# A change to a kernel

A Trainium2 kernel in raw Bass. Each change is traced through the code before it is run; then its result is given, and at the end why.

## The inputs

From the reference program:

~~~python
D_MODEL = 2048
BATCH = 1
SEQ = 256
DEPTH = 2
CHUNK = 64
Q_BLOCK = 128
ROPE_THETA = 10000.0
EPS = 1e-6
NEG = -1e30
D_MIX = D_MODEL
D_FF = 4 * D_MODEL
A_HEADS = 4
A_DQK = D_MIX // 16
A_DV = 2 * A_DQK
A_WIDTH = A_HEADS * A_DV
B_GROUPS = 4
B_CH = D_MIX // 16
B_WIDTH = B_GROUPS * B_CH
B_BLOCK = 128
C_HEADS = 4
C_DH = D_MIX // 16
C_WIDTH = C_HEADS * C_DH
IDX_HEADS = 8
IDX_DH = D_MIX // 32
TOPK_MAX = 256
IN_SIZES = (
    A_HEADS * 2 * A_DQK,
    A_HEADS * 2 * A_DQK,
    A_HEADS * A_DV,
    B_WIDTH,
    B_WIDTH,
    C_WIDTH,
    C_WIDTH,
    C_WIDTH,
    IDX_HEADS * IDX_DH,
    IDX_DH,
    IDX_HEADS,
)
N_IN = sum(IN_SIZES)
kernel_name = "hybrid_diffattn_gmlp_dsa_trunk"
_drawn_inputs = setup_inputs
def setup_inputs(seed: int = 0) -> dict:
    key = jax.random.key(seed)
    ks = jax.random.split(key, 17)
    def nrm(k, shape, s):
        return jax.random.normal(k, shape, jnp.float32) * s
    L = DEPTH
    return {
        "x": nrm(ks[0], (BATCH, SEQ, D_MODEL), 1.0),
        "c": nrm(ks[1], (BATCH, D_MODEL), 1.0),
        "w_mod": nrm(ks[2], (L, D_MODEL, 6 * D_MODEL), 0.5 * D_MODEL ** -0.5),
        "b_mod": nrm(ks[3], (L, 6 * D_MODEL), 0.01),
        "w_in": nrm(ks[4], (L, D_MODEL, N_IN), D_MODEL ** -0.5),
        "w_out": nrm(ks[5], (L, D_MIX, D_MODEL), D_MIX ** -0.5),
        "a_qnorm": 1.0 + nrm(ks[6], (L, A_DQK), 0.05),
        "a_knorm": 1.0 + nrm(ks[7], (L, A_DQK), 0.05),
        "a_lambda": nrm(ks[8], (L, 4, A_DQK), 0.1),
        "a_subln": 1.0 + nrm(ks[9], (L, A_DV), 0.05),
        "b_vnorm": 1.0 + nrm(ks[10], (L, B_WIDTH), 0.05),
        "b_ws": nrm(ks[11], (L, B_GROUPS, B_BLOCK, B_BLOCK), B_BLOCK ** -0.5),
        "b_bias": 1.0 + nrm(ks[12], (L, B_GROUPS, B_BLOCK), 0.1),
        "c_qnorm": 1.0 + nrm(ks[13], (L, C_DH), 0.05),
        "c_knorm": 1.0 + nrm(ks[14], (L, C_DH), 0.05),
        "w_ff1": nrm(ks[15], (L, D_MODEL, D_FF), D_MODEL ** -0.5),
        "w_ff2": nrm(ks[16], (L, D_FF, D_MODEL), D_FF ** -0.5),
    }
def setup_inputs(seed=0):
    import zlib
    import numpy as np
    out = dict(_drawn_inputs(seed))
    spreads = {}
    factors = {'a_qnorm': 8.0,
     'a_knorm': 8.0,
     'a_subln': 4.952,
     'b_vnorm': 8.0,
     'b_bias': 3.747,
     'c_qnorm': 8.0,
     'c_knorm': 8.0}
    for name, (base, spread) in spreads.items():
        noise = np.random.default_rng([zlib.crc32(name.encode()), seed]).standard_normal(out[name].shape)
        drawn = base * np.exp(spread * noise) if base else spread * noise
        out[name] = __import__('jax').numpy.asarray(drawn.astype(out[name].dtype))
    for name, factor in factors.items():
        out[name] = (out[name] * factor).astype(out[name].dtype)
    return out
~~~

## The kernel

This version passes the check below. Parts that the changes do not touch are left out, as marked.

~~~python
import math
from contextlib import ExitStack
import numpy as np
import concourse.bass as bass
from concourse import mybir
F32 = mybir.dt.float32
F32R = mybir.dt.float32r
I32 = mybir.dt.int32
ACT = mybir.ActivationFunctionType
ALU = mybir.AluOpType
AX = mybir.AxisListType
P = 128
D = 2048
S = 256
T = S // P
KT = D // P
DEPTH = 2
D_FF = 4 * D
CHUNK = 64
EPS = 1e-6
NEG = -1e30
TAKEN = -3e38
TOPK = S // 4
DH = 128
IDX_HEADS, IDX_DH = 8, 64
N = 512
UNIT_KT = 2
UNITS = KT // UNIT_KT
RAW_SLOTS, SPLIT_SLOTS, MOD_SLOTS = 4, 2, 4
MODW = 1024
HALF_TILES = KT
QK_SCALE = DH ** -0.5
IDX_SCALE = IDX_HEADS ** -0.5 * IDX_DH ** -0.5
GELU_A, GELU_B = 0.044715, math.sqrt(2.0 / math.pi)
IN_CHUNKS = {
# ... lines 36 to 39 left out
IN_NAMES = list(IN_CHUNKS)
N_IN_CHUNKS = len(IN_NAMES)
N_OUT_CHUNKS = D // N
UP = D // N
ROUNDS = D_FF // D
IN_UNITS = N_IN_CHUNKS * UNITS
STRAIGHT_UNITS = IN_UNITS + N_OUT_CHUNKS * UNITS
ROUND_UNITS = 2 * UP * UNITS
LAYER_UNITS = STRAIGHT_UNITS + ROUNDS * ROUND_UNITS
LAYER_CHUNKS = LAYER_UNITS // UNITS
LAYER_ACT_CHUNKS = N_IN_CHUNKS + ROUNDS * UP
LAYER_DVE_CHUNKS = N_OUT_CHUNKS + ROUNDS * UP
# ... lines 52 to 62 left out
OUT_UNITS = _out_units()
SH1, SC1, G1, SH2, SC2, G2 = range(6)
def mod_plan(l):
    params = [G1, SH2, SC2, G2] if l == 0 else [SC2, G2]
    return [(p, h, UNITS + (2 * i + h) * HALF_TILES) for i, p in enumerate(params) for h in (0, 1)]
ROUND_PARAMS = [SH1, SC1, G1, SH2]
HALVES_BEFORE = [4, 4 + len(mod_plan(0)) + 2 * ROUNDS]
ROPED = ["ck", "cq", "ak0", "aq0", "ak1", "aq1"]
def evac_at(name):
    return IN_NAMES.index(name) * UNITS + UNITS + 1
GROUPS = {"C": 46, "A0": 67, "A1": 91}
def _steps():
# ... lines 75 to 103 left out
    pe += [("z_B", 106), ("T_xB", 110)]
    pe += [("gb_0", 44), ("gb_1", 45)]
    dve += [("g_0", 46), ("g_1", 47)]
    return [[x for x in sorted(s, key=lambda x: x[1])] for s in (pe, act, dve)]
PE_SIDE, ACT_SIDE, DVE_SIDE = _steps()
def build_trunk(nc, x, c, w_mod, b_mod, w_in, w_out, a_qnorm, a_knorm, a_lambda, a_subln, b_vnorm,
                b_ws, b_bias, c_qnorm, c_knorm, w_ff1, w_ff2, rope, out):
    ctx = ExitStack()
    def sb(name, shape, dt=F32):
        return ctx.enter_context(nc.sbuf_tensor(name, shape, dt))
    def ps(name, shape):
        return ctx.enter_context(nc.psum_tensor(name, shape, F32))
    def sem(name):
        return ctx.enter_context(nc.semaphore(name))
    with ctx:
        x_sb = sb("x_sb", [P, T, D])
# ... lines 120 to 126 left out
        raw_mod = sb("raw_mod", [P, MOD_SLOTS, MODW])
        mod_acc = sb("mod_acc", [P, 2, MODW])
        gate = sb("gate", [P, D])
        stage = sb("stage", [P, 4, T * N])
        keys = sb("keys", [P, 4, S])
        queries = sb("queries", [P, 4, S])
        values = sb("values", [P, T, N])
        scores = sb("scores", [P, 4, S])
        probs_t = sb("probs_t", [P, 8, P])
        mask = sb("mask", [P, T, S])
        idx_keys = sb("idx_keys", [P, 2, S])
        square = sb("square", [P, N])
        ident = sb("ident", [P, P])
        ones = sb("ones", [P, 1])
        rope_sb = sb("rope_sb", [P, T, 2 * DH + 2 * IDX_DH])
# ... lines 142 to 145 left out
        qk_gain = sb("qk_gain", [P, 4, DH])
        sub_gain = sb("sub_gain", [P, 2 * DH])
        v_gain = sb("v_gain", [P, N])
        ws_raw = sb("ws_raw", [P, 4, P])
        ws_t = sb("ws_t", [P, 4, P])
        bias_raw = sb("bias_raw", [4, P])
        bias_t = sb("bias_t", [P, 4])
# ... lines 153 to 173 left out
        main = [ps(f"main{i}", [P, T, N]) for i in range(2)]
        aux = [ps(f"aux{i}", [P, T * N]) for i in range(2)]
        raw_loaded = [sem(f"raw_loaded{i}") for i in range(RAW_SLOTS)]
        hi_ready, lo_ready, unit_used = sem("hi_ready"), sem("lo_ready"), sem("unit_used")
        mod_loaded = [sem(f"mod_loaded{i}") for i in range(MOD_SLOTS)]
        mod_used, mod_reduced, mod_ready = sem("mod_used"), sem("mod_reduced"), sem("mod_ready")
        main_free_act, main_free_dve = sem("main_free_act"), sem("main_free_dve")
# ... lines 181 to 189 left out
        gated, x_ready = sem("gated"), sem("x_ready")
# ... lines 191 to 196 left out
        def step_value(steps, name):
            return [s for s, _ in steps].index(name) + 1
        def after_pe(eng, l, name):
            eng.wait_ge(pe_step[l], step_value(PE_SIDE, name))
        def after_act(eng, l, name):
            eng.wait_ge(act_step[l], step_value(ACT_SIDE, name))
        def after_dve(eng, l, name):
            eng.wait_ge(dve_step[l], step_value(DVE_SIDE, name))
        def mod_halves(l):
            return {u0 + i: (HALVES_BEFORE[l] + n, p, h, i)
                    for n, (p, h, u0) in enumerate(mod_plan(l)) for i in range(HALF_TILES)}
        def round_tile_at(i):
            return 2 + (i * 15) // 8
        ROUND_TILES = {round_tile_at(i): i for i in range(2 * HALF_TILES)}
        aux_of = {}
        block = ctx.enter_context(nc.Block())
        @block.tensor
        def _(pe):
            held = [None, None]
            taken = [0]
            def take_aux(key, free):
                n = taken[0] % 2
                taken[0] += 1
# ... lines 220 to 224 left out
            def act_frees(l, name):
                return act_step[l], step_value(ACT_SIDE, name)
            def dve_frees(l, name):
                return dve_step[l], step_value(DVE_SIDE, name)
            def products(slot, left_hi, left_lo, kt0, first, last, bank, width=N):
                for s in range(UNIT_KT):
                    kt = kt0 + s
                    for t in range(T):
# ... lines 233 to 239 left out
                        ins = nc.tensor.matmul(acc, lo, w_hi[:, slot, s, 0:width], start=False, stop=end)
                ins.then_inc(unit_used, 1)
            def transposes(dst, src):
                for t in range(T):
                    blocks = src(t).rearrange("p (b c) -> p b c", c=P)
                    for b in range(blocks.shape[1]):
                        at = b * S + t * P
                        ins = nc.tensor.transpose(dst[:, at:at + P], blocks[:, b, :], ident[:])
                return ins
            def mod_reduce(half, param, h, done):
                l = 0 if half < HALVES_BEFORE[0] + len(mod_plan(0)) else 1
                dst = take_aux(("mod", half), (mod_ready, half + 1))
# ... lines 252 to 359 left out
            def norm(nn):
                for g in range(4):
                    dst = take_aux(("norm", nn, g), (norm_h, 4 * nn + g + 1))
                    pe.wait_ge(norm_x, 4 * nn + g + 1)
                    transposes(dst, lambda t: stage[:, g % 2, t * N:(t + 1) * N]).then_inc(norm_t, 1)
            def ff_round(l, q, base, k_end):
                r0 = l * ROUNDS * UP + UP * q
                for k in range(2, k_end):
                    n = base + k
                    up = k % ROUND_UNITS < UP * UNITS
                    j = k // UNITS
                    pe.wait_ge(lo_ready, n + 1)
                    if k % UNITS == 0:
                        c2 = j - 2
                        if j % 8 in (0, 1, 6, 7):
                            pe.wait_ge(main_free_dve, l * LAYER_DVE_CHUNKS + N_OUT_CHUNKS + UP * q
                                       + (j - 2 - UP if j >= 6 else j - 2) + 1)
                        else:
                            pe.wait_ge(main_free_act, l * LAYER_ACT_CHUNKS + N_IN_CHUNKS + UP * q + c2 + 1)
                    if not up and k % UNITS in (0, 2, 4, 6) and j == UP:
                        pe.wait_ge(hidden_lo, r0 + (k % UNITS) // 2 + 1)
                    left = (act_hi, act_lo) if up else (mid_hi, mid_lo)
                    products(k % SPLIT_SLOTS, left[0], left[1], UNIT_KT * (k % UNITS), k % UNITS == 0,
                             k % UNITS == UNITS - 1, (l * LAYER_CHUNKS + N_IN_CHUNKS + N_OUT_CHUNKS + j) % 2)
                    if k % UNITS == 1 and 1 <= j <= UP:
                        i = j - 1
                        if l == 0:
                            free = (mod_ready, round_half(q) - 1 + i) if i < 2 else (hidden_lo, r0 + i - 1)
                        else:
                            free = (hidden_lo, r0 + i - 1)
                        pe.wait_ge(*free)
                        pe.wait_ge(hidden_ready, r0 + i + 1)
                        transposes(aux[(aux0 + i) % 2],
                                   lambda t: stage[:, 0, t * N:(t + 1) * N]).then_inc(hidden_t, 1)
                    if l == 0 and k == 36:
                        round_reduce(q, 0, r0)
                    if l == 0 and k == 62:
                        round_reduce(q, 1, r0)
            def round_half(q):
                return HALVES_BEFORE[0] + len(mod_plan(0)) + 2 * q
            def round_reduce(q, h, r0):
                pe.wait_ge(hidden_lo, r0 + 3 + h)
                pe.wait_ge(mod_used, HALF_TILES * (round_half(q) + h + 1))
                dst, cols = aux[(aux0 + h) % 2], MODW // P
                nc.tensor.matmul(dst[:, 0:cols], b_mod_sb[:, 1, :],
                                 ident[0:96, bass.ds(q * KT + h * cols, cols)], start=True, stop=False)
                for j in range(cols):
                    ins = nc.tensor.matmul(dst[:, j:j + 1], mod_acc[:, h, j * P:(j + 1) * P], ones[:],
                                           start=False, stop=(j == cols - 1))
                ins.then_inc(mod_reduced, 1)
            def g1_halves(l):
                return HALVES_BEFORE[0] + 2 if l == 0 else HALVES_BEFORE[0] + len(mod_plan(0)) + 6
# ... lines 412 to 419 left out
            for l in range(DEPTH):
# ... lines 421 to 462 left out
                for k in (0, 1):
                    pe.wait_ge(lo_ready, base + k + 1)
                    if k == 0:
                        pe.wait_ge(norm_split, 4 * (2 * l + 1) + 1)
                        pe.wait_ge(main_free_dve, l * LAYER_DVE_CHUNKS + N_OUT_CHUNKS - 1)
                    products(k, act_hi, act_lo, UNIT_KT * k, k == 0, False,
                             (l * LAYER_CHUNKS + N_IN_CHUNKS + N_OUT_CHUNKS) % 2)
                for i in (0, 1):
                    dst = take_aux(("gb2", l, i), (gate2_ready, 2 * l + i + 1))
                    if i == 0:
                        pe.wait_ge(mod_ready, HALVES_BEFORE[l] + len(mod_plan(l)))
                    gate_rows(G2, i, dst).then_inc(gate_sum, 1)
                pe.wait_ge(norm_split, 4 * (2 * l + 2))
# ... lines 476 to 486 left out
        def _(act):
            links = [0]
            def link(ins):
                links[0] += 1
                ins.then_inc(act_link, 1)
                act.wait_ge(act_link, links[0])
            def round_hi(n, n_over_slots, slot, half, width=N):
                act.wait_ge(raw_loaded[slot], 16 * (n_over_slots + 1))
                if not isinstance(n, int) or n >= SPLIT_SLOTS:
                    act.wait_ge(unit_used, n - 1)
                nc.scalar.activation(w_hi[:, half, :, 0:width], raw_w[:, slot, :, 0:width],
                                     ACT.Copy).then_inc(hi_ready, 1)
            def hi(n):
                k = n % LAYER_UNITS
                width = IN_CHUNKS[IN_NAMES[k // UNITS]][1] if k < IN_UNITS else N
                round_hi(n, n // RAW_SLOTS, n % RAW_SLOTS, n % SPLIT_SLOTS, width)
            def side(l, name):
# ... lines 504 to 507 left out
                if kind == "ev":
                    c = IN_NAMES.index(what)
                    bank, width = main[(l * LAYER_CHUNKS + c) % 2], IN_CHUNKS[what][1]
                    act.wait_ge(unit_used, l * LAYER_UNITS + UNITS * (c + 1))
                    if what in ("cv", "av0", "av1"):
                        if what != "cv":
                            after_pe(act, l, {"av0": "oC1", "av1": "oA01"}[what])
                        nc.scalar.activation(values[:], bank[:], ACT.Copy).then_inc(main_free_act, 1)
                        act.wait_ge(main_free_act, l * LAYER_ACT_CHUNKS + c + 1)
                        act.sem_inc(done, 1)
# ... lines 518 to 599 left out
            def norm(nn, x_count):
                l, second = divmod(nn, 2)
                if x_count:
                    act.wait_ge(x_ready, x_count)
                else:
                    act.wait_ge(x_loaded, 16 * T)
                    act.wait_ge(lam_dots, 1)
                for t in range(T):
                    junk = stage[:, 2 * t:2 * t + 2, :].rearrange("p a b -> p (a b)")
                    ins = nc.scalar.activation(junk, x_sb[:, t, :], ACT.Square, accum_out=row_ss[:, t:t + 1])
                ins.then_inc(norm_ss, 1)
                act.wait_ge(norm_r, nn + 1)
                shift = SH2 if second else SH1
                def rows(g):
                    if g >= 2:
                        act.wait_ge(norm_t, 4 * nn + g - 1)
                    for t in range(T):
                        ins = nc.scalar.activation(stage[:, g % 2, t * N:(t + 1) * N],
                                                   x_sb[:, t, g * N:(g + 1) * N], ACT.Copy,
                                                   scale=row_r[:, t:t + 1])
                    ins.then_inc(norm_x, 1)
                def modulate(g):
                    act.wait_ge(norm_t, 4 * nn + g + 1)
                    if g >= 2:
                        act.wait_ge(norm_split, 4 * nn + g - 1)
                    src = aux[aux_of["norm", nn, g]]
                    for j in range(4):
                        kt = 4 * g + j
                        ins = nc.scalar.activation(stage[:, 2 + g % 2, j * S:(j + 1) * S],
                                                   src[:, j * S:(j + 1) * S], ACT.Identity,
                                                   bias=mod_col[:, shift, kt:kt + 1],
                                                   scale=scale_col[:, kt:kt + 1])
                    ins.then_inc(norm_h, 1)
                rows(0)
                rows(1)
                modulate(0)
                rows(2)
                modulate(1)
                rows(3)
                modulate(2)
                modulate(3)
            def ff_round(l, q, base, k_end):
                r0 = l * ROUNDS * UP + UP * q
                for k in range(2, k_end):
                    round_hi(base + k, (l * LAYER_UNITS + STRAIGHT_UNITS) // RAW_SLOTS
                             + (ROUND_UNITS // RAW_SLOTS) * q + k // RAW_SLOTS,
                             k % RAW_SLOTS, k % SPLIT_SLOTS)
                    j, u = divmod(k, UNITS)
                    if u == 1 and 1 <= j <= UP:
                        i = j - 1
                        bank = main[(l * LAYER_CHUNKS + N_IN_CHUNKS + N_OUT_CHUNKS + i) % 2]
                        act.wait_ge(unit_used, base + UNITS * j)
                        nc.scalar.activation(stage[:, 0, :], bank[:].rearrange("p t n -> p (t n)"),
                                             ACT.Relu).then_inc(main_free_act, 1)
                        act.wait_ge(main_free_act,
                                    l * LAYER_ACT_CHUNKS + N_IN_CHUNKS + UP * q + i + 1)
                        nc.scalar.activation(stage[:, 0, :], stage[:, 0, :],
                                             ACT.Square).then_inc(hidden_ready, 1)
                    if u == 3 and 1 <= j <= UP:
                        i = j - 1
                        act.wait_ge(hidden_t, r0 + i + 1)
                        nc.scalar.activation(mid_hi[:, 4 * i:4 * i + 4, :].rearrange("p a b -> p (a b)"),
                                             aux[(aux_of["rounds", l] + i) % 2][:],
                                             ACT.Copy).then_inc(hidden_hi, 1)
# ... lines 664 to 674 left out
            nc.scalar.activation(lam[:], lam[:], ACT.Exp).then_inc(lam_exp, 1)
            for l in range(DEPTH):
                first = l * LAYER_UNITS
                hi(first)
                hi(first + 1)
                norm(2 * l, l * LAYER_DVE_CHUNKS)
                steps = list(ACT_SIDE)
                for k in range(2, STRAIGHT_UNITS + 2):
                    hi(first + k)
                    while steps and steps[0][1] <= k:
                        side(l, steps.pop(0)[0])
                assert not steps
                norm(2 * l + 1, l * LAYER_DVE_CHUNKS + N_OUT_CHUNKS)
                base = first + STRAIGHT_UNITS
                with act.Fori(0, ROUNDS - 1) as q:
                    ff_round(l, q, base + ROUND_UNITS * q, ROUND_UNITS + 2)
                q = ROUNDS - 1
                ff_round(l, q, base + ROUND_UNITS * q, ROUND_UNITS)
        @block.vector
        def _(dve):
            links = [0]
            V = nc.vector
            def link(ins):
                links[0] += 1
                ins.then_inc(dve_link, 1)
                dve.wait_ge(dve_link, links[0])
            def lo(n, slot, half, width=N):
                dve.wait_ge(hi_ready, n + 1)
                V.tensor_tensor(w_lo[:, half, :, 0:width], raw_w[:, slot, :, 0:width],
                                w_hi[:, half, :, 0:width].bitcast(F32), ALU.subtract).then_inc(lo_ready, 1)
            def straight_lo(n):
                k = n % LAYER_UNITS
                width = IN_CHUNKS[IN_NAMES[k // UNITS]][1] if k < IN_UNITS else N
                lo(n, n % RAW_SLOTS, n % SPLIT_SLOTS, width)
            def mod_tile(half, h, kt, over_slots):
                m = HALF_TILES * half + kt
                slot = kt % MOD_SLOTS
                dve.wait_ge(mod_loaded[slot], 16 * (over_slots + 1))
                acc, tile = mod_acc[:, h, :], raw_mod[:, slot, :]
                if kt == 0:
                    if not isinstance(half, int) or half >= 2:
                        dve.wait_ge(mod_reduced, half - 1)
                    V.tensor_scalar(acc, tile, c_act[:, 0:1], None, ALU.mult).then_inc(mod_used, 1)
                else:
                    dve.wait_ge(mod_used, m)
                    V.scalar_tensor_tensor(out=acc, in0=tile, scalar=c_act[:, kt:kt + 1], in1=acc,
                                           op0=ALU.mult, op1=ALU.add).then_inc(mod_used, 1)
            def mod_columns(half, param, h, src):
                dve.wait_ge(mod_reduced, half + 1)
                at = param * KT + h * (MODW // P)
                cols = mod_col[:].rearrange("p a b -> p (a b)")
                V.tensor_copy(cols[:, bass.ds(at, MODW // P)], src[:, 0:MODW // P]).then_inc(mod_ready, 1)
            def rsqrt(out, ss, inv_n, n):
                v, g, w = newton[:, 0, 0:n], newton[:, 1, 0:n], newton[:, 2, 0:n]
# ... lines 729 to 945 left out
            def norm(nn):
                l, second = divmod(nn, 2)
                V.tensor_scalar(scale_col[:], mod_col[:, SC2 if second else SC1, :], 1.0, None, ALU.add)
                dve.wait_ge(norm_ss, nn + 1)
                rsqrt(row_r[:], row_ss[:], 1.0 / D, T).then_inc(norm_r, 1)
            def split(nn):
                for g in range(4):
                    dve.wait_ge(norm_h, 4 * nn + g + 1)
                    rows = stage[:, 2 + g % 2, :].rearrange("p (a b) -> p a b", a=4)
                    kts = slice(4 * g, 4 * g + 4)
                    link(V.tensor_copy(act_hi[:, kts, :], rows))
                    V.tensor_tensor(act_lo[:, kts, :], rows, act_hi[:, kts, :].bitcast(F32),
                                    ALU.subtract).then_inc(norm_split, 1)
            def add_chunk(bank, j, used, count):
                dve.wait_ge(unit_used, used)
                cols = slice(j * N, (j + 1) * N)
                work = stage[:, 2, :].rearrange("p (t n) -> p t n", t=T)
                V.tensor_tensor(work, main[bank][:], gate[:, cols].unsqueeze(1).broadcast_to([P, T, N]),
                                ALU.mult).then_inc(main_free_dve, 1)
                dve.wait_ge(main_free_dve, count)
                V.tensor_tensor(x_sb[:, :, cols], x_sb[:, :, cols], work, ALU.add).then_inc(x_ready, 1)
            def ff_round(l, q, base, k_end):
                r0 = l * ROUNDS * UP + UP * q
                for k in range(2, k_end):
                    lo(base + k, k % RAW_SLOTS, k % SPLIT_SLOTS)
                    j, u = divmod(k, UNITS)
                    if l == 0 and k in ROUND_TILES:
                        h, kt = divmod(ROUND_TILES[k], HALF_TILES)
                        half = round_half(q) + h
                        mod_tile(half, h, kt, (HALF_TILES // MOD_SLOTS) * half + kt // MOD_SLOTS)
                    if u == 4 and 1 <= j <= UP:
                        i = j - 1
                        dve.wait_ge(hidden_hi, r0 + i + 1)
                        V.tensor_tensor(mid_lo[:, 4 * i:4 * i + 4, :].rearrange("p a b -> p (a b)"),
                                        aux[(aux_of["rounds", l] + i) % 2][:],
                                        mid_hi[:, 4 * i:4 * i + 4, :].bitcast(F32).rearrange("p a b -> p (a b)"),
                                        ALU.subtract).then_inc(hidden_lo, 1)
                    if l == 0 and k in (38, 64):
                        round_columns(l, q, 0 if k == 38 else 1)
                    if u == 1 and j > UP:
                        add_down(l, q, base, j - 1)
                if k_end == ROUND_UNITS:
                    if l == 0:
                        round_columns(l, q, 1)
                    add_down(l, q, base, 2 * UP - 1)
            def round_half(q):
                return HALVES_BEFORE[0] + len(mod_plan(0)) + 2 * q
            def round_columns(l, q, h):
                mod_columns(round_half(q) + h, q, h, aux[(aux_of["rounds", l] + h) % 2])
            def add_down(l, q, base, j):
                add_chunk((l * LAYER_CHUNKS + N_IN_CHUNKS + N_OUT_CHUNKS + j) % 2, j - UP,
                          base + UNITS * (j + 1),
                          l * LAYER_DVE_CHUNKS + N_OUT_CHUNKS + UP * q + j - UP + 1)
            dve.wait_ge(lam_loaded, 16)
            prod = stage[:, 2, 0:DEPTH * 2 * DH].rearrange("p (a b) -> p a b", b=DH)
            both = stage[:, 1, 0:DEPTH * 4 * DH].rearrange("p (a m b) -> p a m b", m=2, b=DH)
            link(V.tensor_tensor(prod, both[:, :, 0, :], both[:, :, 1, :], ALU.mult))
            V.tensor_reduce(lam[:], prod, AX.X, ALU.add).then_inc(lam_dots, 1)
            dve.wait_ge(c_exp_ready, 1)
            link(V.tensor_copy(c_raw[:], aux[aux_of["c"]][:, 0:KT]))
# ... lines 1006 to 1021 left out
            mod_columns(half, half // 2, half % 2, aux[aux_of["mod", half]])
            for l in range(DEPTH):
                first = l * LAYER_UNITS
                straight_lo(first)
                straight_lo(first + 1)
                dve.wait_ge(mod_ready, HALVES_BEFORE[l])
                norm(2 * l)
                split(2 * l)
                plan = mod_halves(l)
                steps = list(DVE_SIDE)
                finished = {IN_UNITS + i + 2: OUT_UNITS[i][0] for i in range(N_OUT_CHUNKS * UNITS)
                            if OUT_UNITS[i][3]}
                for k in range(2, STRAIGHT_UNITS + 2):
                    straight_lo(first + k)
                    if k in plan:
                        half, p, h, kt = plan[k]
                        mod_tile(half, h, kt, (HALF_TILES * half + kt) // MOD_SLOTS)
                    if k - 3 in plan and plan[k - 3][3] == HALF_TILES - 1:
                        half, p, h, _ = plan[k - 3]
                        mod_columns(half, p, h, aux[aux_of["mod", half]])
                    if k in finished:
                        j = finished[k]
                        add_chunk((l * LAYER_CHUNKS + N_IN_CHUNKS + j) % 2, j, first + k - 1,
                                  l * LAYER_DVE_CHUNKS + j + 1)
                    while steps and steps[0][1] <= k:
                        side(l, steps.pop(0)[0])
                assert not steps
                if STRAIGHT_UNITS - 1 in plan:
                    half, p, h, _ = plan[STRAIGHT_UNITS - 1]
                    mod_columns(half, p, h, aux[aux_of["mod", half]])
                dve.wait_ge(mod_ready, HALVES_BEFORE[l] + len(mod_plan(l)))
                norm(2 * l + 1)
                split(2 * l + 1)
# ... lines 1055 to 1057 left out
                                  aux[aux_of["gb2", l, i]][:]).then_inc(gate2_ready, 1)
                base = first + STRAIGHT_UNITS
                with dve.Fori(0, ROUNDS - 1) as q:
                    ff_round(l, q, base + ROUND_UNITS * q, ROUND_UNITS + 2)
                q = ROUNDS - 1
                ff_round(l, q, base + ROUND_UNITS * q, ROUND_UNITS)
        @block.gpsimd
        def _(pool):
            nc.gpsimd.memset(ident[:], 0.0).then_inc(ident_ready, 1)
            nc.gpsimd.memset(ones[:], 1.0).then_inc(zeroed, 1)
            pool.wait_ge(ident_ready, 1)
            nc.gpsimd.affine_select(out=ident[:], in_=ident[:], compare_op=ALU.not_equal, fill=1.0, base=0,
                                    pattern=[[-1, P]], channel_multiplier=1).then_inc(ident_ready, 1)
            def load_mod(l, m, kt, col):
                if not isinstance(m, int) or m >= MOD_SLOTS:
                    pool.wait_ge(mod_used, m - MOD_SLOTS + 1)
                pool.dma_start(raw_mod[:, kt % MOD_SLOTS, :],
                               w_mod[l, kt * P:(kt + 1) * P, bass.ds(col, MODW)]
                               ).then_inc(mod_loaded[kt % MOD_SLOTS], 16)
            for half in range(HALVES_BEFORE[0]):
                for kt in range(HALF_TILES):
                    load_mod(0, HALF_TILES * half + kt, kt, (half // 2) * D + (half % 2) * MODW)
            for l in range(DEPTH):
                for i, (p, h, _) in enumerate(mod_plan(l)):
                    half = HALVES_BEFORE[l] + i
                    for kt in range(HALF_TILES):
                        load_mod(l, HALF_TILES * half + kt, kt, p * D + h * MODW)
                if l == 0:
                    first = HALF_TILES * (HALVES_BEFORE[0] + len(mod_plan(0)))
                    with pool.Fori(0, ROUNDS) as q:
                        for i in range(2 * HALF_TILES):
                            h, kt = divmod(i, HALF_TILES)
                            load_mod(1, first + 2 * HALF_TILES * q + i, kt, q * D + h * MODW)
        @block.sync
        def _(sp):
            def load_unit(n, slot, src):
                if not isinstance(n, int) or n >= RAW_SLOTS:
                    sp.wait_ge(lo_ready, n - RAW_SLOTS + 1)
                width = src.shape[-1]
                sp.dma_start(raw_w[:, slot, :, 0:width],
                             src.rearrange("(s p) n -> p s n", p=P)).then_inc(raw_loaded[slot], 16)
            sp.dma_start(c_rows[:], c[0, :].rearrange("(a b) -> a b", b=P)).then_inc(c_loaded, 16)
            sp.dma_start(stage[:, 1, 0:DEPTH * 4 * DH],
                         a_lambda.rearrange("l m d -> (l m d)").partition_broadcast(P)).then_inc(lam_loaded, 16)
            sp.dma_start(b_mod_sb[:], b_mod.rearrange("l (r c) -> r l c", c=P)).then_inc(const_loaded, 16)
            sp.dma_start(rope_sb[:], rope.rearrange("(t p) n -> p t n", p=P)).then_inc(const_loaded, 16)
            for t in range(T):
                sp.dma_start(x_sb[:, t, :], x[0, t * P:(t + 1) * P, :]).then_inc(x_loaded, 16)
            for l in range(DEPTH):
                if l:
                    after_pe(sp, l - 1, PE_SIDE[-1][0])
                    after_act(sp, l - 1, ACT_SIDE[-1][0])
                    after_dve(sp, l - 1, DVE_SIDE[-1][0])
                loaded = gains_loaded[l]
                for i, gain in enumerate((a_qnorm, a_knorm, c_qnorm, c_knorm)):
                    sp.dma_start(qk_gain[:, i, :], gain[l, :].partition_broadcast(P)).then_inc(loaded, 16)
                sp.dma_start(sub_gain[:], a_subln[l, :].partition_broadcast(P)).then_inc(loaded, 16)
                sp.dma_start(v_gain[:], b_vnorm[l, :].partition_broadcast(P)).then_inc(loaded, 16)
                sp.dma_start(ws_raw[:], b_ws[l].rearrange("g i j -> i g j")).then_inc(loaded, 16)
                sp.dma_start(bias_raw[:], b_bias[l]).then_inc(loaded, 16)
                for k in range(STRAIGHT_UNITS):
                    n = l * LAYER_UNITS + k
                    if k < IN_UNITS:
                        j, u = divmod(k, UNITS)
                        col, width = IN_CHUNKS[IN_NAMES[j]]
                        src = w_in[l, UNIT_KT * P * u:UNIT_KT * P * (u + 1), col:col + width]
                    else:
                        j, kt0, _, _ = OUT_UNITS[k - IN_UNITS]
                        src = w_out[l, kt0 * P:(kt0 + UNIT_KT) * P, j * N:(j + 1) * N]
                    load_unit(n, n % RAW_SLOTS, src)
                base = l * LAYER_UNITS + STRAIGHT_UNITS
                with sp.Fori(0, ROUNDS) as q:
                    for k in range(ROUND_UNITS):
                        j, u = divmod(k, UNITS)
                        if j < UP:
                            src = w_ff1[l, UNIT_KT * P * u:UNIT_KT * P * (u + 1), bass.ds(q * D + j * N, N)]
                        else:
                            src = w_ff2[l, bass.ds(q * D + UNIT_KT * P * u, UNIT_KT * P),
                                        (j - UP) * N:(j - UP + 1) * N]
                        load_unit(base + ROUND_UNITS * q + k, k % RAW_SLOTS, src)
            for j in range(D // N):
                sp.wait_ge(x_ready, DEPTH * LAYER_DVE_CHUNKS - UP + j + 1)
                for t in range(T):
                    sp.dma_start(out[0, t * P:(t + 1) * P, j * N:(j + 1) * N],
                                 x_sb[:, t, j * N:(j + 1) * N]).then_inc(stored, 16)
            sp.wait_ge(stored, 16 * T * (D // N))
_INS = ["x", "c", "w_mod", "b_mod", "w_in", "w_out", "a_qnorm", "a_knorm", "a_lambda", "a_subln", "b_vnorm",
        "b_ws", "b_bias", "c_qnorm", "c_knorm", "w_ff1", "w_ff2"]
def rope_table():
    parts = []
    for dim in (DH, IDX_DH):
        inv = np.float32(1.0) / (np.float32(10000.0) ** (np.arange(0, dim, 2, dtype=np.float32) / np.float32(dim)))
        ang = np.arange(S, dtype=np.float32)[:, None] * inv[None, :].astype(np.float32)
        cos, sin = np.cos(ang), np.sin(ang)
        parts += [cos, cos, -sin, sin]
    return np.ascontiguousarray(np.concatenate(parts, axis=1), dtype=np.float32)
def kernel(**inputs):
    import concourse.bacc as bacc
    from concourse.bass_utils import run_bass_kernel_spmd
    nc = bacc.Bacc("TRN2", target_bir_lowering=False, num_devices=1)
    arrays = {f"in_{n}_dram": np.ascontiguousarray(inputs[n]) for n in _INS}
    arrays["in_rope_dram"] = rope_table()
    args = [nc.dram_tensor(n, a.shape, mybir.dt.from_np(a.dtype), kind="ExternalInput").ap()
            for n, a in arrays.items()]
    args.append(nc.dram_tensor("out_dram", (1, S, D), F32, kind="ExternalOutput").ap())
    build_trunk(nc, *args)
    r = run_bass_kernel_spmd(nc, [arrays], core_ids=[0])
    return r.results[0]["out_dram"]
~~~

## The check

Each version is built for the chip and then run in the instruction-level simulator with its race detector on. The run must end, and the outputs must be finite and agree with the reference within bounds. A version can fail by a data race, a semaphore race, a deadlock, NaN or inf, wrong values, a read of memory that it has not written, or a refusal by the build. The simulator fills memory that was never written with NaN and refuses most reads of bytes that still belong to an earlier tile.

## Change 1, to the kernel above

~~~diff
--- before.py
+++ after.py
@@ -26,7 +26,8 @@
 N = 512
 UNIT_KT = 2
 UNITS = KT // UNIT_KT
-RAW_SLOTS, SPLIT_SLOTS, MOD_SLOTS = 4, 2, 4
+RAW_SLOTS, SPLIT_SLOTS, MOD_SLOTS = 4, 4, 4
+AHEAD = SPLIT_SLOTS - 2
 MODW = 1024
 HALF_TILES = KT
 QK_SCALE = DH ** -0.5
@@ -104,7 +105,8 @@
     pe += [("z_B", 106), ("T_xB", 110)]
     pe += [("gb_0", 44), ("gb_1", 45)]
     dve += [("g_0", 46), ("g_1", 47)]
-    return [[x for x in sorted(s, key=lambda x: x[1])] for s in (pe, act, dve)]
+    act, dve = ([(name, at + AHEAD) for name, at in s] for s in (act, dve))
+    return [sorted(s, key=lambda x: x[1]) for s in (pe, act, dve)]
 PE_SIDE, ACT_SIDE, DVE_SIDE = _steps()
 def build_trunk(nc, x, c, w_mod, b_mod, w_in, w_out, a_qnorm, a_knorm, a_lambda, a_subln, b_vnorm,
                 b_ws, b_bias, c_qnorm, c_knorm, w_ff1, w_ff2, rope, out):
@@ -134,8 +136,8 @@
         scores = sb("scores", [P, 4, S])
         probs_t = sb("probs_t", [P, 8, P])
         mask = sb("mask", [P, T, S])
-        idx_keys = sb("idx_keys", [P, 2, S])
-        square = sb("square", [P, N])
+        idx_keys = probs_t[:].rearrange("p a b -> p (a b)")[:, 0:2 * S].rearrange("p (a b) -> p a b", a=2)
+        square = probs_t[:].rearrange("p a b -> p (a b)")[:, N:2 * N]
         ident = sb("ident", [P, P])
         ones = sb("ones", [P, 1])
         rope_sb = sb("rope_sb", [P, T, 2 * DH + 2 * IDX_DH])
@@ -146,7 +148,7 @@
         qk_gain = sb("qk_gain", [P, 4, DH])
         sub_gain = sb("sub_gain", [P, 2 * DH])
         v_gain = sb("v_gain", [P, N])
-        ws_raw = sb("ws_raw", [P, 4, P])
+        ws_raw = values[:].rearrange("p t n -> p (t n)")[:, 0:N].rearrange("p (g j) -> p g j", g=4)
         ws_t = sb("ws_t", [P, 4, P])
         bias_raw = sb("bias_raw", [4, P])
         bias_t = sb("bias_t", [P, 4])
@@ -206,7 +208,7 @@
             return {u0 + i: (HALVES_BEFORE[l] + n, p, h, i)
                     for n, (p, h, u0) in enumerate(mod_plan(l)) for i in range(HALF_TILES)}
         def round_tile_at(i):
-            return 2 + (i * 15) // 8
+            return 2 + AHEAD + (i * 15) // 8
         ROUND_TILES = {round_tile_at(i): i for i in range(2 * HALF_TILES)}
         aux_of = {}
         block = ctx.enter_context(nc.Block())
@@ -391,7 +393,7 @@
                         pe.wait_ge(hidden_ready, r0 + i + 1)
                         transposes(aux[(aux0 + i) % 2],
                                    lambda t: stage[:, 0, t * N:(t + 1) * N]).then_inc(hidden_t, 1)
-                    if l == 0 and k == 36:
+                    if l == 0 and k == 34:
                         round_reduce(q, 0, r0)
                     if l == 0 and k == 62:
                         round_reduce(q, 1, r0)
@@ -493,7 +495,7 @@
             def round_hi(n, n_over_slots, slot, half, width=N):
                 act.wait_ge(raw_loaded[slot], 16 * (n_over_slots + 1))
                 if not isinstance(n, int) or n >= SPLIT_SLOTS:
-                    act.wait_ge(unit_used, n - 1)
+                    act.wait_ge(unit_used, n - SPLIT_SLOTS + 1)
                 nc.scalar.activation(w_hi[:, half, :, 0:width], raw_w[:, slot, :, 0:width],
                                      ACT.Copy).then_inc(hi_ready, 1)
             def hi(n):
@@ -640,12 +642,12 @@
                 modulate(3)
             def ff_round(l, q, base, k_end):
                 r0 = l * ROUNDS * UP + UP * q
-                for k in range(2, k_end):
+                for k in range(2 + AHEAD, k_end):
                     round_hi(base + k, (l * LAYER_UNITS + STRAIGHT_UNITS) // RAW_SLOTS
                              + (ROUND_UNITS // RAW_SLOTS) * q + k // RAW_SLOTS,
                              k % RAW_SLOTS, k % SPLIT_SLOTS)
                     j, u = divmod(k, UNITS)
-                    if u == 1 and 1 <= j <= UP:
+                    if u == 1 + AHEAD and 1 <= j <= UP:
                         i = j - 1
                         bank = main[(l * LAYER_CHUNKS + N_IN_CHUNKS + N_OUT_CHUNKS + i) % 2]
                         act.wait_ge(unit_used, base + UNITS * j)
@@ -655,7 +657,7 @@
                                     l * LAYER_ACT_CHUNKS + N_IN_CHUNKS + UP * q + i + 1)
                         nc.scalar.activation(stage[:, 0, :], stage[:, 0, :],
                                              ACT.Square).then_inc(hidden_ready, 1)
-                    if u == 3 and 1 <= j <= UP:
+                    if u == 3 + AHEAD and 1 <= j <= UP:
                         i = j - 1
                         act.wait_ge(hidden_t, r0 + i + 1)
                         nc.scalar.activation(mid_hi[:, 4 * i:4 * i + 4, :].rearrange("p a b -> p (a b)"),
@@ -675,11 +677,11 @@
             nc.scalar.activation(lam[:], lam[:], ACT.Exp).then_inc(lam_exp, 1)
             for l in range(DEPTH):
                 first = l * LAYER_UNITS
-                hi(first)
-                hi(first + 1)
+                for k in range(2 + AHEAD):
+                    hi(first + k)
                 norm(2 * l, l * LAYER_DVE_CHUNKS)
                 steps = list(ACT_SIDE)
-                for k in range(2, STRAIGHT_UNITS + 2):
+                for k in range(2 + AHEAD, STRAIGHT_UNITS + 2 + AHEAD):
                     hi(first + k)
                     while steps and steps[0][1] <= k:
                         side(l, steps.pop(0)[0])
@@ -687,7 +689,7 @@
                 norm(2 * l + 1, l * LAYER_DVE_CHUNKS + N_OUT_CHUNKS)
                 base = first + STRAIGHT_UNITS
                 with act.Fori(0, ROUNDS - 1) as q:
-                    ff_round(l, q, base + ROUND_UNITS * q, ROUND_UNITS + 2)
+                    ff_round(l, q, base + ROUND_UNITS * q, ROUND_UNITS + 2 + AHEAD)
                 q = ROUNDS - 1
                 ff_round(l, q, base + ROUND_UNITS * q, ROUND_UNITS)
         @block.vector
@@ -956,46 +958,56 @@
                     link(V.tensor_copy(act_hi[:, kts, :], rows))
                     V.tensor_tensor(act_lo[:, kts, :], rows, act_hi[:, kts, :].bitcast(F32),
                                     ALU.subtract).then_inc(norm_split, 1)
-            def add_chunk(bank, j, used, count):
+            def gate_chunk(bank, j, used, before):
                 dve.wait_ge(unit_used, used)
+                if before is not None:
+                    dve.wait_ge(x_ready, before)
+                V.tensor_tensor(stage[:, 2, :].rearrange("p (t n) -> p t n", t=T), main[bank][:],
+                                gate[:, j * N:(j + 1) * N].unsqueeze(1).broadcast_to([P, T, N]),
+                                ALU.mult).then_inc(main_free_dve, 1)
+            def add_chunk(j, count):
                 cols = slice(j * N, (j + 1) * N)
-                work = stage[:, 2, :].rearrange("p (t n) -> p t n", t=T)
-                V.tensor_tensor(work, main[bank][:], gate[:, cols].unsqueeze(1).broadcast_to([P, T, N]),
-                                ALU.mult).then_inc(main_free_dve, 1)
                 dve.wait_ge(main_free_dve, count)
-                V.tensor_tensor(x_sb[:, :, cols], x_sb[:, :, cols], work, ALU.add).then_inc(x_ready, 1)
+                V.tensor_tensor(x_sb[:, :, cols], x_sb[:, :, cols],
+                                stage[:, 2, :].rearrange("p (t n) -> p t n", t=T), ALU.add).then_inc(x_ready, 1)
             def ff_round(l, q, base, k_end):
                 r0 = l * ROUNDS * UP + UP * q
-                for k in range(2, k_end):
+                for k in range(2 + AHEAD, k_end):
                     lo(base + k, k % RAW_SLOTS, k % SPLIT_SLOTS)
                     j, u = divmod(k, UNITS)
                     if l == 0 and k in ROUND_TILES:
                         h, kt = divmod(ROUND_TILES[k], HALF_TILES)
                         half = round_half(q) + h
                         mod_tile(half, h, kt, (HALF_TILES // MOD_SLOTS) * half + kt // MOD_SLOTS)
-                    if u == 4 and 1 <= j <= UP:
+                    if u == 4 + AHEAD and 1 <= j <= UP:
                         i = j - 1
                         dve.wait_ge(hidden_hi, r0 + i + 1)
                         V.tensor_tensor(mid_lo[:, 4 * i:4 * i + 4, :].rearrange("p a b -> p (a b)"),
                                         aux[(aux_of["rounds", l] + i) % 2][:],
                                         mid_hi[:, 4 * i:4 * i + 4, :].bitcast(F32).rearrange("p a b -> p (a b)"),
                                         ALU.subtract).then_inc(hidden_lo, 1)
-                    if l == 0 and k in (38, 64):
-                        round_columns(l, q, 0 if k == 38 else 1)
-                    if u == 1 and j > UP:
-                        add_down(l, q, base, j - 1)
+                    if l == 0 and k in (36 + AHEAD, 64 + AHEAD - 1):
+                        round_columns(l, q, 0 if k == 36 + AHEAD else 1)
+                    if u == 1 + AHEAD and j > UP:
+                        gate_down(l, q, base, j - 1)
+                    if u == 2 + AHEAD and j > UP:
+                        add_down(l, q, j - 1)
                 if k_end == ROUND_UNITS:
                     if l == 0:
                         round_columns(l, q, 1)
-                    add_down(l, q, base, 2 * UP - 1)
+                    gate_down(l, q, base, 2 * UP - 1)
+                    add_down(l, q, 2 * UP - 1)
             def round_half(q):
                 return HALVES_BEFORE[0] + len(mod_plan(0)) + 2 * q
             def round_columns(l, q, h):
                 mod_columns(round_half(q) + h, q, h, aux[(aux_of["rounds", l] + h) % 2])
-            def add_down(l, q, base, j):
-                add_chunk((l * LAYER_CHUNKS + N_IN_CHUNKS + N_OUT_CHUNKS + j) % 2, j - UP,
-                          base + UNITS * (j + 1),
-                          l * LAYER_DVE_CHUNKS + N_OUT_CHUNKS + UP * q + j - UP + 1)
+            def down_count(l, q, j):
+                return l * LAYER_DVE_CHUNKS + N_OUT_CHUNKS + UP * q + j - UP
+            def gate_down(l, q, base, j):
+                gate_chunk((l * LAYER_CHUNKS + N_IN_CHUNKS + N_OUT_CHUNKS + j) % 2, j - UP,
+                           base + UNITS * (j + 1), down_count(l, q, j))
+            def add_down(l, q, j):
+                add_chunk(j - UP, down_count(l, q, j) + 1)
             dve.wait_ge(lam_loaded, 16)
             prod = stage[:, 2, 0:DEPTH * 2 * DH].rearrange("p (a b) -> p a b", b=DH)
             both = stage[:, 1, 0:DEPTH * 4 * DH].rearrange("p (a m b) -> p a m b", m=2, b=DH)
@@ -1022,27 +1034,29 @@
             mod_columns(half, half // 2, half % 2, aux[aux_of["mod", half]])
             for l in range(DEPTH):
                 first = l * LAYER_UNITS
-                straight_lo(first)
-                straight_lo(first + 1)
+                for k in range(2 + AHEAD):
+                    straight_lo(first + k)
                 dve.wait_ge(mod_ready, HALVES_BEFORE[l])
                 norm(2 * l)
                 split(2 * l)
                 plan = mod_halves(l)
                 steps = list(DVE_SIDE)
-                finished = {IN_UNITS + i + 2: OUT_UNITS[i][0] for i in range(N_OUT_CHUNKS * UNITS)
+                finished = {IN_UNITS + i + 2 + AHEAD: OUT_UNITS[i][0] for i in range(N_OUT_CHUNKS * UNITS)
                             if OUT_UNITS[i][3]}
-                for k in range(2, STRAIGHT_UNITS + 2):
+                for k in range(2 + AHEAD, STRAIGHT_UNITS + 2 + AHEAD):
                     straight_lo(first + k)
                     if k in plan:
                         half, p, h, kt = plan[k]
                         mod_tile(half, h, kt, (HALF_TILES * half + kt) // MOD_SLOTS)
-                    if k - 3 in plan and plan[k - 3][3] == HALF_TILES - 1:
-                        half, p, h, _ = plan[k - 3]
+                    if k - 3 - AHEAD in plan and plan[k - 3 - AHEAD][3] == HALF_TILES - 1:
+                        half, p, h, _ = plan[k - 3 - AHEAD]
                         mod_columns(half, p, h, aux[aux_of["mod", half]])
                     if k in finished:
                         j = finished[k]
-                        add_chunk((l * LAYER_CHUNKS + N_IN_CHUNKS + j) % 2, j, first + k - 1,
-                                  l * LAYER_DVE_CHUNKS + j + 1)
+                        count = l * LAYER_DVE_CHUNKS + j
+                        gate_chunk((l * LAYER_CHUNKS + N_IN_CHUNKS + j) % 2, j, first + k - 1 - AHEAD,
+                                   count or None)
+                        add_chunk(j, count + 1)
                     while steps and steps[0][1] <= k:
                         side(l, steps.pop(0)[0])
                 assert not steps
@@ -1058,7 +1072,7 @@
                                   aux[aux_of["gb2", l, i]][:]).then_inc(gate2_ready, 1)
                 base = first + STRAIGHT_UNITS
                 with dve.Fori(0, ROUNDS - 1) as q:
-                    ff_round(l, q, base + ROUND_UNITS * q, ROUND_UNITS + 2)
+                    ff_round(l, q, base + ROUND_UNITS * q, ROUND_UNITS + 2 + AHEAD)
                 q = ROUNDS - 1
                 ff_round(l, q, base + ROUND_UNITS * q, ROUND_UNITS)
         @block.gpsimd
@@ -1068,26 +1082,6 @@
             pool.wait_ge(ident_ready, 1)
             nc.gpsimd.affine_select(out=ident[:], in_=ident[:], compare_op=ALU.not_equal, fill=1.0, base=0,
                                     pattern=[[-1, P]], channel_multiplier=1).then_inc(ident_ready, 1)
-            def load_mod(l, m, kt, col):
-                if not isinstance(m, int) or m >= MOD_SLOTS:
-                    pool.wait_ge(mod_used, m - MOD_SLOTS + 1)
-                pool.dma_start(raw_mod[:, kt % MOD_SLOTS, :],
-                               w_mod[l, kt * P:(kt + 1) * P, bass.ds(col, MODW)]
-                               ).then_inc(mod_loaded[kt % MOD_SLOTS], 16)
-            for half in range(HALVES_BEFORE[0]):
-                for kt in range(HALF_TILES):
-                    load_mod(0, HALF_TILES * half + kt, kt, (half // 2) * D + (half % 2) * MODW)
-            for l in range(DEPTH):
-                for i, (p, h, _) in enumerate(mod_plan(l)):
-                    half = HALVES_BEFORE[l] + i
-                    for kt in range(HALF_TILES):
-                        load_mod(l, HALF_TILES * half + kt, kt, p * D + h * MODW)
-                if l == 0:
-                    first = HALF_TILES * (HALVES_BEFORE[0] + len(mod_plan(0)))
-                    with pool.Fori(0, ROUNDS) as q:
-                        for i in range(2 * HALF_TILES):
-                            h, kt = divmod(i, HALF_TILES)
-                            load_mod(1, first + 2 * HALF_TILES * q + i, kt, q * D + h * MODW)
         @block.sync
         def _(sp):
             def load_unit(n, slot, src):
@@ -1096,6 +1090,12 @@
                 width = src.shape[-1]
                 sp.dma_start(raw_w[:, slot, :, 0:width],
                              src.rearrange("(s p) n -> p s n", p=P)).then_inc(raw_loaded[slot], 16)
+            def load_mod(l, half, param, h, kt):
+                m, slot = HALF_TILES * half + kt, kt % MOD_SLOTS
+                if not isinstance(m, int) or m >= MOD_SLOTS:
+                    sp.wait_ge(mod_used, m - MOD_SLOTS + 1)
+                sp.dma_start(raw_mod[:, slot, :], w_mod[l, kt * P:(kt + 1) * P, bass.ds(param * D + h * MODW, MODW)]
+                             ).then_inc(mod_loaded[slot], 16)
             sp.dma_start(c_rows[:], c[0, :].rearrange("(a b) -> a b", b=P)).then_inc(c_loaded, 16)
             sp.dma_start(stage[:, 1, 0:DEPTH * 4 * DH],
                          a_lambda.rearrange("l m d -> (l m d)").partition_broadcast(P)).then_inc(lam_loaded, 16)
@@ -1103,6 +1103,9 @@
             sp.dma_start(rope_sb[:], rope.rearrange("(t p) n -> p t n", p=P)).then_inc(const_loaded, 16)
             for t in range(T):
                 sp.dma_start(x_sb[:, t, :], x[0, t * P:(t + 1) * P, :]).then_inc(x_loaded, 16)
+            for half in range(HALVES_BEFORE[0]):
+                for kt in range(HALF_TILES):
+                    load_mod(0, half, half // 2, half % 2, kt)
             for l in range(DEPTH):
                 if l:
                     after_pe(sp, l - 1, PE_SIDE[-1][0])
@@ -1115,6 +1118,7 @@
                 sp.dma_start(v_gain[:], b_vnorm[l, :].partition_broadcast(P)).then_inc(loaded, 16)
                 sp.dma_start(ws_raw[:], b_ws[l].rearrange("g i j -> i g j")).then_inc(loaded, 16)
                 sp.dma_start(bias_raw[:], b_bias[l]).then_inc(loaded, 16)
+                plan = mod_halves(l)
                 for k in range(STRAIGHT_UNITS):
                     n = l * LAYER_UNITS + k
                     if k < IN_UNITS:
@@ -1125,6 +1129,8 @@
                         j, kt0, _, _ = OUT_UNITS[k - IN_UNITS]
                         src = w_out[l, kt0 * P:(kt0 + UNIT_KT) * P, j * N:(j + 1) * N]
                     load_unit(n, n % RAW_SLOTS, src)
+                    if k in plan:
+                        load_mod(l, *plan[k])
                 base = l * LAYER_UNITS + STRAIGHT_UNITS
                 with sp.Fori(0, ROUNDS) as q:
                     for k in range(ROUND_UNITS):
@@ -1135,6 +1141,9 @@
                             src = w_ff2[l, bass.ds(q * D + UNIT_KT * P * u, UNIT_KT * P),
                                         (j - UP) * N:(j - UP + 1) * N]
                         load_unit(base + ROUND_UNITS * q + k, k % RAW_SLOTS, src)
+                        if l == 0 and k in ROUND_TILES:
+                            h, kt = divmod(ROUND_TILES[k], HALF_TILES)
+                            load_mod(1, HALVES_BEFORE[0] + len(mod_plan(0)) + 2 * q + h, q, h, kt)
             for j in range(D // N):
                 sp.wait_ge(x_ready, DEPTH * LAYER_DVE_CHUNKS - UP + j + 1)
                 for t in range(T):
@@ -1154,7 +1163,7 @@
 def kernel(**inputs):
     import concourse.bacc as bacc
     from concourse.bass_utils import run_bass_kernel_spmd
-    nc = bacc.Bacc("TRN2", target_bir_lowering=False, num_devices=1)
+    nc = bacc.Bacc("TRN2", target_bir_lowering=False, num_devices=1, dynamic_dma_scratch_size=1024)
     arrays = {f"in_{n}_dram": np.ascontiguousarray(inputs[n]) for n in _INS}
     arrays["in_rope_dram"] = rope_table()
     args = [nc.dram_tensor(n, a.shape, mybir.dt.from_np(a.dtype), kind="ExternalInput").ap()
~~~

### Trace

1. The diff, in order.
- `SPLIT_SLOTS` 2→4, new `AHEAD` = 2. ACT and DVE side steps move 2 units later.
- `idx_keys` and `square` become views of `probs_t`; `ws_raw` becomes a view of `values`.
- `round_tile_at` +2; PE's `round_reduce(q, 0)` moves from k 36 to 34.
- `round_hi` waits `unit_used` at n - 3 instead of n - 1.
- ACT rounds: loop bounds and the u tests shift by `AHEAD`; straight prologue and loop likewise.
- DVE: `add_chunk` is split into `gate_chunk` (main bank → `stage[:, 2]`, `main_free_dve`) and `add_chunk` (`x_sb`, `x_ready`); round tests, the half-1 `round_columns` (k 64 to 65) and straight part shift.
- `load_mod` moves from the Pool queue to SP, interleaved with `load_unit`; DMA scratch becomes 1024.

2. Space. The slot count adds two slots each to `w_hi` and `w_lo`, whose declarations are in the left-out lines 120 to 126. By their use (`[P, slot, 2, 512]` of four bytes) a slot is 4096 bytes, so +16384. Three buffers of 2048 go (-6144), and if the scratch falls from the 16 KiB carveout that the Trainium skill gives on its SBUF page, another -15360. Net is about -5120, so no growth. No printed DMA is issued by Pool any more.

3. Split slots. Does ACT overwrite a `w_hi` half that PE still reads? For unit n, half n % 4 was last used by unit n - 4; `act.wait_ge(unit_used, n - SPLIT_SLOTS + 1)` asks for n - 3 completions, that is units 0..n-4. At n = 4 that is 1 (unit 0). `lo` comes after `hi_ready` n + 1, so it inherits the wait. The PE index `k % SPLIT_SLOTS` matches because `STRAIGHT_UNITS` and 64 are multiples of 4 (both whole chunks of 8 units). Closed by that wait.

4. SP with both streams. Can `load_mod` block `load_unit` in a cycle? SP at straight unit k issues the raw load, which needs `lo_ready` n - 3, then the tile, which needs `mod_used` m - 3, hence only an earlier tile. DVE takes `straight_lo(k)` and then tile k, both already issued or awaiting earlier DVE work. The four initial halves are issued before any unit, and DVE's printed `mod_columns` stands before `straight_lo(first)`. In a round the tiles are at 4 + (i*15)//8: i = 0 gives 4, i = 15 gives 32, i = 31 gives 62. SP and DVE use the same table, so the orders agree. No cycle here.

5. Round reduce at k = 34. Does PE wait for something behind itself? It needs `hidden_lo` r0 + 3, which DVE gives for i = 2 at j = 3, u = 6, k = 30, and the half-0 tiles, the last at k = 32. DVE's `lo` at 32 needs only units 0..28. PE therefore passes. DVE takes the columns at k = 38, where `lo(38)` needs units 0..34; `round_reduce` follows unit 34. Half 1: last tile at 62, PE reduce after unit 62, DVE columns at k = 65, that is 64 + 2 - 1. `lo` at 65 needs units 0..61. It closes too.

6. Hidden chunk. ACT's Relu at u = 3 (k = 11, 19, 27, 35) waits for `unit_used` base + 8j. PE's transpose at k = 9, 17, 25, 33 waits for `hidden_ready`. ACT at k = 35 needs units 0..31 for its `hi`, and PE has issued unit 33 before waiting. ACT's `hi` at 37 needs units 0..33, still before the transposes' position. Then `mid_hi` at u = 5 and `mid_lo` at u = 6 (k = 38 for i = 3). PE's wait at k = 38, `k % UNITS` = 6, for `hidden_lo` r0 + 4 needs `lo` at 38, then DVE's `hidden_lo` of k = 38, with `round_columns` only after it. Satisfiable.

7. The divided down chunk. `UNITS` = 8, `UP` = 4, `ROUND_UNITS` = 64, `ROUNDS` = 4. For the loop trips, `dve.Fori(0, ROUNDS - 1)` passes `k_end` = 64 + 2 + 2 = 68, so k runs 4..67.
`if u == 1 + AHEAD and j > UP: gate_down(...)` hits u = 3 with j = 5, 6, 7, 8: k = 43, 51, 59, 67. Four gates.
`if u == 2 + AHEAD and j > UP: add_down(l, q, j - 1)` hits u = 4: k = 44, 52, 60 and 68. Is k = 68 inside? `range(4, 68)` ends at 67. So only three adds are issued in each looped trip; chunk j = 7 is gated into `stage[:, 2]` and never added.

8. Does another line make up the missing add? The tail `add_down(l, q, 2 * UP - 1)` stands under `if k_end == ROUND_UNITS`, which is true only in the final round, where it serves q = 3. The next trip starts at k = 4, where j = 0, so `j > UP` fails. Nothing printed supplies it.

9. Consequence on the counters, layer 0. The straight part calls `add_chunk` for four finished chunks, so `x_ready` = 4. Trip q = 0: the gate at k = 43 waits `down_count(0, 0, 4)` = 4 + 0 + 0 = 4, met. Adds at 44, 52, 60 bring `x_ready` to 5, 6, 7; the gates at 51, 59, 67 wait for 5, 6, 7, each met. The trip ends with `x_ready` = 7 and `main_free_dve` = 8.
Trip q = 1: the gate at k = 43, j - 1 = 4, waits `before` = 4 + 4*1 + 0 = 8. `dve.wait_ge(x_ready, 8)` finds 7. The only printed increment of `x_ready` is in `add_chunk`, and the next one is at k = 44 on this same DVE stream, behind the wait. DVE stops for ever; `lo_ready` stalls, PE and ACT starve, SP waits for `lo_ready` and the output stores never start.

10. Aliases. `ws_raw` lies in `values`, written by ACT at `"cv"` and the `av` chunks; its readers and the uses of `square` and `idx_keys` are in the left-out lines and in `side`. The layer 1 load follows the last steps of PE, ACT and DVE of layer 0. A race there stays possible but is not shown.

11. Weighing. The missing add at k = 68 is certain on every schedule: DVE waits for 8 on a semaphore that only it can raise and that stands at 7. The aliases are only open questions in unseen lines. The wait precedes any output, so wrong values cannot come first. The forecast is a hang in the second feed-forward round of layer 0.

Verdict before the run: it deadlocks (chance of passing: 3 in 100).

### Result

The version deadlocked.

~~~text
DeadlockException: Deadlock detected!
simulate(): machine quiescent with 30 timeline(s) still parked — deadlock:
  core 0 I-13253: parked on SemWait { wait: SyncWait { sync_type: semaphore, id: 137, ant_name: Some("x_ready"), wait_mode: sem_ge_reg, wait_value: None, wait_reg: Some("DVE_tmp_13200") }, receive_overhead_ns: 7 }
  core 0 I-17838: parked on SemWait { wait: SyncWait { sync_type: semaphore, id: 96, ant_name: Some("barrier_Pool_Activation_PE_DVE_SP_gather"), wait_mode: sem_ge_imm, wait_value: Some(4), wait_reg: None }, receive_overhead_ns: 8 }
  core 0 I-17976: parked on SemWait { wait: SyncWait { sync_type: semaphore, id: 105, ant_name: Some("lo_ready"), wait_mode: sem_ge_reg, wait_value: None, wait_reg: Some("SP_tmp_16653") }, receive_overhead_ns: 0 }
  core 0 I-3126: parked on SemWait { wait: SyncWait { sync_type: semaphore, id: 105, ant_name: Some("lo_ready"), wait_mode: sem_ge_reg, wait_value: None, wait_reg: Some("PE_tmp_3123") }, receive_overhead_ns: 29 }
[cut]
~~~

## Trying a fix

Steps 7 to 9 found this fault: the first line's `x_ready` wait on `DVE_tmp_13200` is likely the gate asking for 8 where 7 stands, because k = 68 is never reached. The two `lo_ready` waits, on SP and PE, follow from it; the message is cut.

~~~diff
--- before.py
+++ after.py
@@ -997,5 +997,5 @@
                         round_columns(l, q, 1)
                     gate_down(l, q, base, 2 * UP - 1)
-                    add_down(l, q, 2 * UP - 1)
+                add_down(l, q, 2 * UP - 1)
             def round_half(q):
                 return HALVES_BEFORE[0] + len(mod_plan(0)) + 2 * q
~~~

Each looped trip now ends with its fourth add after the gate at k = 67, so x_ready reaches 8, 12 and 16 for the next gates in layer 0. The final round still adds exactly four times. Space and the queue order of the loads are unchanged. The risk is a fault hidden in layer 1, chiefly the ws_raw load into values or the probs_t views, whose uses are partly unseen. Chance of passing: 82 in 100.

The patched version passed the check.

The run confirms that the dedented `add_down(l, q, 2 * UP - 1)` cures the hang in the simulator (the patched version was not run on a chip) and that the feared aliases drew no complaint there. It proves no single hunk of the change. Given up is the one-unit distance between gate and add for chunk j = 7 in looped trips, as in the last round.

## Why change 1 failed

The rule comes from the code: a wait on a count that only the same queue raises later, behind that wait, can never be met. Before the change one call at `u == 1 and j > UP` gated and added together, last at k = 65, inside its range. A chip would hang as well (not run): the Trainium skill's page on debugging hangs names unsatisfiable semaphore waits as a usual cause.

The trace in hindsight. The forecast was right, and by the real cause. Steps 7 and 9 decided it, and both hold: the first counted the adds against the range, the second carried the missing one to the wait in the next trip. The aliases of step 10 rested on left-out lines. The patched version keeps them, so the simulator does not object to them there, which settles nothing about the chip.

To carry over. When a software-pipelined loop body is split into a produce step and a consume step one unit later, check on every path that the last consume step is issued, inside the range or in a tail or the next trip, before any wait on the count that it raises.
